# A change to a kernel

A Trainium2 kernel in raw Bass. Each change is traced through the code before it is run; then its result is given, and at the end why.

## The inputs

From the reference program:

~~~python
D_MODEL = 1024
BATCH = 1
SEQ = 512
DEPTH = 1
N_BRANCH = 4
BR_WIDTH = 512
CONV_K = 4
NORM_EPS = 1e-6
GDN_HEADS = 4
GDN_DK = 128
GDN_DV = 128
GDN_CHUNK = 64
GLA_HEADS = 4
GLA_DK = 64
GLA_DV = 128
GLA_LOWRANK = 16
GLA_GATE_NORMALIZER = 16.0
GLA_CHUNK = 64
SSD_HEADS = 8
SSD_HEADDIM = 64
SSD_STATE = 128
SSD_GROUPS = 2
SSD_CHUNK = 64
NSA_HEADS = 8
NSA_KV_HEADS = 2
NSA_HEADDIM = 64
CMP_BLOCK = 32
CMP_STRIDE = 16
SEL_BLOCK = 64
SEL_TOPK = 16
WINDOW = 512
NSA_QBLOCK = 64
FORCED_SCORE = 1e4
GDN_QK = GDN_HEADS * GDN_DK
GDN_V = GDN_HEADS * GDN_DV
GLA_K = GLA_HEADS * GLA_DK
GLA_V = GLA_HEADS * GLA_DV
SSD_INNER = SSD_HEADS * SSD_HEADDIM
SSD_BC = SSD_GROUPS * SSD_STATE
NSA_Q = NSA_HEADS * NSA_HEADDIM
NSA_KV = NSA_KV_HEADS * NSA_HEADDIM
D_IN = sum(w for _, w in IN_SPLITS)
F32 = jnp.float32
_first_inputs = first_inputs
_narrow_inputs = first_inputs
N_MEM = 256
ATTN_HEADS = 8
ATTN_HEAD_DIM = D_MODEL // 16
RET_HEADS = 4
RET_QK_DIM = D_MODEL // 16
def setup_inputs(seed=0):
    out = dict(first_inputs(seed))
    for name, value in second_inputs(seed + 1).items():
        if name != "x":
            out[name + "_2"] = value
    return out
def setup_inputs(seed=0):
    import zlib
    import numpy as np
    out = dict(_drawn_inputs(seed))
    spreads = {}
    factors = {'mem_2': 6.192,
     'norm_mix_w_2': 8.0,
     'attn_q_norm_w_2': 8.0,
     'attn_k_norm_w_2': 8.0,
     'ret_decay_f_2': 47.648,
     'ret_decay_b_2': 47.968,
     'ret_gn_w_2': 8.0,
     'norm_mem_w_2': 8.0,
     'norm_memkv_w_2': 8.0,
     'w_mq_2': 7.453,
     'w_mkv_2': 5.737,
     'mem_q_norm_w_2': 8.0,
     'mem_k_norm_w_2': 8.0,
     'w_mo_2': 5.932,
     'norm_moe_w_2': 8.0,
     'w_group_2': 3.023,
     'w_router_2': 2.929,
     'w_exp_gate_2': 2.768}
    for name, (base, spread) in spreads.items():
        noise = np.random.default_rng([zlib.crc32(name.encode()), seed]).standard_normal(out[name].shape)
        drawn = base * np.exp(spread * noise) if base else spread * noise
        out[name] = jnp.asarray(drawn.astype(out[name].dtype))
    for name, factor in factors.items():
        out[name] = (out[name] * factor).astype(out[name].dtype)
    return out
~~~

## The kernel

This version passes the check below. Parts that the changes do not touch are left out, as marked.

~~~python
import itertools
import math
from contextlib import ExitStack
import numpy as np
import concourse.bass as bass
from concourse import mybir
F32 = mybir.dt.float32
F32R = mybir.dt.float32r
I32 = mybir.dt.int32
U32 = mybir.dt.uint32
ALU = mybir.AluOpType
ACT = mybir.ActivationFunctionType
AX = mybir.AxisListType
P = 128
# ... lines 15 to 17 left out
NT = SEQ // P
# ... lines 19 to 37 left out
N_EXPERTS = 32
N_GROUPS = 4
FF = 512
SLOTS = 64
# ... lines 42 to 108 left out
    def up(self, by=1):
        self.n += by
        return self.sem, by
    def at(self, k):
        return self.sem, self.base + k
    def now(self):
        return self.sem, self.n
class Core:
# ... lines 117 to 140 left out
    def sb(self, stack, name, shape, dt=F32):
        self.uid += 1
        return stack.enter_context(self.nc.sbuf_tensor(f"{name}_{self.uid}", shape, dt))
    def ps(self, stack, name, shape=(P, SEQ), dt=F32):
        self.uid += 1
        return stack.enter_context(self.nc.psum_tensor(f"{name}_{self.uid}", list(shape), dt))
# ... lines 147 to 159 left out
def sum_of(nc, out, pairs):
    for n, (lhsT, rhs) in enumerate(pairs):
        last = nc.tensor.matmul(out, lhsT, rhs, start=(n == 0), stop=(n == len(pairs) - 1))
    return last
# ... lines 164 to 168 left out
def placed(core, name, offset, shape, dt=F32):
    core.uid += 1
    return core.nc.alloc_sbuf_tensor_at(f"{name}_{core.uid}", shape, dt, offset=core.work + offset)
class Dense:
    SLOTS, HIGHS, WIDTH = 3, 2, 3072
    def __init__(self, core, stack, units):
        self.core, self.units = core, units
        self.at = {name: n for n, (name, _) in enumerate(units)}
        self.ring = core.sb(stack, "unit_ring", [P, self.SLOTS, self.WIDTH])
        self.low = core.nc.alloc_sbuf_tensor_at("unit_low", [P, self.SLOTS, self.WIDTH], F32R,
                                                offset=core.nc.sbuf_base - self.SLOTS * self.WIDTH * 4)
        self.high = core.sb(stack, "unit_high", [P, self.HIGHS, self.WIDTH], F32R)
        self.tails = [core.nc.sbuf_base - (self.HIGHS - i) * self.WIDTH * 4 + 8 * KB for i in range(-self.SLOTS, self.HIGHS)]
        self.bank = [core.ps(stack, f"dense{b}") for b in range(2)]
# ... lines 183 to 188 left out
    def tail(self, i, name, shape, offset=0):
# ... lines 190 to 209 left out
        _, k, c = self.units[n][1][part]
# ... lines 211 to 227 left out
        now, self.pieces_left = self.pieces_left[:count], self.pieces_left[count:]
# ... lines 229 to 253 left out
    def fill(self, emit, after=None):
# ... lines 255 to 264 left out
    def channels(self, n, part, col, src, kd=KD, ntok=SEQ, after=None, chunks=None):
# ... lines 266 to 281 left out
    def channels_by_half(self, n, part, col, src, kd=KD, after=None, chunks=None):
# ... lines 283 to 369 left out
        _, token, b = bank_fill
        @self.core.section.vector
        def _(dve):
            dve.wait_ge(*token)
            read(dve, self.bank[b]).then_inc(*self.core.vfree.up())
# ... lines 375 to 377 left out
        _, token, b = bank_fill
        @self.core.section.scalar
        def _(act):
            act.wait_ge(*token)
            read(act, self.bank[b]).then_inc(*self.core.afree.up())
# ... lines 383 to 412 left out
        _, token, b = got
# ... lines 414 to 455 left out
def dense_z(core, ring, S, name, z, temps, halves=False):
# ... lines 457 to 514 left out
def dense_merge(core, ring, S, n, merged, temps, halves=False):
    nc = core.nc
    gated, added = core.sig("gate_tanh"), core.sig("branch_added")
    for i in range(4):
        unit = ring.at[f"merge{n}_{i}"]
        for c in range(2):
# ... lines 521 to 524 left out
            t, part = temps[:, gb], temps[:, 2 + gb]
# ... lines 526 to 545 left out
            if n:
                product, before = core.vfree.now(), S.pool_chunk.get(chunk)
                @core.section.gpsimd
                def _(pool):
# ... lines 550 to 552 left out
                    nc.gpsimd.tensor_tensor(merged[:, chunk, :], merged[:, chunk, :], part, ALU.add).then_inc(*added.up())
# ... lines 554 to 579 left out
def last_merge(core, ring, S, merged, held, temps):
# ... lines 581 to 586 left out
        _, token, b = ring.channels(unit, 0, chunk % 2 * P, S.hT)
        ring.round(3)
        at = b if chunk < 6 else None
        t, before = (temps[:, b], S.temp_free[b]) if chunk < 6 else (held[:, chunk - 4, :], held_free[chunk - 4])
# ... lines 591 to 601 left out
    def product(chunk):
        i = max(0, chunk // 2 - 1)
        unit = ring.at[f"merge3_branch{i}"]
        last = chunk in (3, 5, 7)
        _, token, b = ring.channels(unit, 0, (chunk if chunk < 4 else chunk % 2) * P, S.yT, kd=4, after=S.yT_ready)
# ... lines 607 to 609 left out
        part, part_free = temps[:, 2 + b], S.temp_free[2 + b]
        @core.section.vector
        def _(dve):
# ... lines 613 to 616 left out
            nc.vector.scalar_tensor_tensor(out=part, in0=t, scalar=1.0, in1=ring.bank[b][:], op0=ALU.add, op1=ALU.mult).then_inc(*core.vfree.up())
# ... lines 618 to 620 left out
        before = S.pool_chunk[chunk]
        @core.section.gpsimd
        def _(pool):
            pool.wait_ge(*taken)
            pool.wait_ge(*before)
            nc.gpsimd.tensor_tensor(merged[:, chunk, :], merged[:, chunk, :], part, ALU.add).then_inc(*added.up())
# ... lines 627 to 647 left out
def gdn_core(core, S, dec, y, qT, kT, vT, k, v, attnT, place, scratch):
    nc, ins, c = core.nc, core.ins, S.banks
    H, B = 4, 64
# ... lines 651 to 657 stand in the diff
    flat = [(qT[:, h, :], ("gdn_q%d" % (h // 2), h % 2)) for h in range(H)] + [(kT[:, h, :], ("gdn_k%d" % (h // 2), h % 2)) for h in range(H)]
    squared, summed = [], []
    def sum_squares(g):
        @section.tensor
        def _(pe):
            pe.wait_ge(*squared[g])
            S.take(pe, g % 2)
            nc.tensor.matmul(c[g % 2][:], core.ones, sq[:, g % 2, :], start=True, stop=True).then_inc(*products.up())
# ... lines 666 to 726 left out
            def _(act):
                act.wait_ge(*turned)
                nc.scalar.copy(dst, src).then_inc(*scalars.up())
# ... lines 730 to 732 left out
            def _(dve):
                dve.wait_ge(*turned)
                nc.vector.tensor_copy(dst, src).then_inc(*vectors.up())
# ... lines 736 to 749 left out
    def _(sp):
        at, _ = core.const_at["level0"]
        masks = ins["shape_constants"][:, at:at + 6 * P].rearrange("p (l n) -> p l n", n=P)
        for s in halves:
            sp.dma_start(level[s], masks[s, :, s]).then_inc(*core.dma.up(16))
            sp.dma_start(one_b[s], core.const("ident")[s, s]).then_inc(*core.dma.up(16))
    levels_landed = core.dma.now()
    scored, decayed = {}, {}
    def scores(t):
        rows, kk, qk = c[t % 2], c[2 + t % 2], c[4 + t % 2]
        tile = slice(t * P, (t + 1) * P)
        @section.tensor
        def _(pe):
            S.take(pe, t % 2, 2 + t % 2, 4 + t % 2)
            if t == 0:
# ... lines 765 to 771 stand in the diff
                last = nc.tensor.matmul(qk[:, h * P:(h + 1) * P], kT[:, h, tile], qT[:, h, tile], start=True, stop=True)
            last.then_inc(*products.up())
        got = products.now()
        dl, da, dq = (decays[t % 2][:, i, :] for i in range(3))
        before = decayed.get(t - 2)
        @section.vector
        def _(dve):
# ... lines 779 to 785 left out
            r, l, a = four(rows[:]), four(dl), four(da)
            link(nc.vector.tensor_tensor(l, strict[:].unsqueeze(1).to_broadcast([P, H, P]), r, ALU.subtract))
            link(nc.vector.tensor_tensor(a, causal[:].unsqueeze(1).to_broadcast([P, H, P]), r, ALU.add))
            link(nc.vector.tensor_tensor(l, l, hb(cum, t), ALU.add))
            nc.vector.tensor_tensor(a, a, hb(cum, t), ALU.subtract).then_inc(*vectors.up())
        spread = vectors.now()
        @section.scalar
        def _(act):
# ... lines 794 to 798 left out
            nc.scalar.activation(dq, rows[:], ACT.Exp).then_inc(*scalars.up())
# ... lines 800 to 802 left out
        def _(pool):
            q, l = qT[:, :, tile], four(dl)
            pool.wait_ge(*exped)
            nc.gpsimd.tensor_tensor(l, l, hb(beta, t), ALU.mult).then_inc(*pools.up())
# ... lines 807 to 810 left out
        dl, da, _ = (decays[t % 2][:, i, :] for i in range(3))
# ... lines 812 to 893 left out
    def update(j):
        lvl, t = jobs[j]
        @section.vector
        def _(dve):
            if lvl == 0:
# ... lines 899 to 902 left out
                nc.vector.tensor_tensor(invT_b[:, t], ones, first[j % 2], ALU.subtract).then_inc(*vectors.up())
# ... lines 904 to 906 left out
            if lvl < LEVELS - 1:
                nc.vector.tensor_tensor(invT_b[:, t], invT_b[:, t], second[j % 2], ALU.subtract)
                nc.vector.tensor_tensor(inv_b[:, t], inv_b[:, t], third[j % 2], ALU.subtract).then_inc(*vectors.up())
# ... lines 910 to 913 left out
            nc.vector.tensor_tensor(inv_b[s, t], inv_b[s, t], third[j % 2][s], ALU.subtract).then_inc(*vectors.up())
# ... lines 915 to 941 left out
        def _(dve):
            dve.wait_ge(*twice[j])
            nc.vector.memset(four(invT[:, t, :])[halves[1], :, halves[0]], 0.0)
            nc.vector.tensor_scalar(four(invT[:, t, :])[0:B, :, B:P], second[j % 2][0:B], -1.0, None, ALU.mult).then_inc(*vectors.up())
# ... lines 946 to 1006 left out
        def _(act):
            act.wait_ge(*solved[t])
            nc.scalar.copy(u[:, t, :], c[t % 2][:])
            nc.scalar.copy(wT[:, t, :], c[2 + t % 2][:]).then_inc(*scalars.up())
# ... lines 1011 to 1015 left out
    def _(dve):
        nc.vector.memset(state[:], 0.0).then_inc(*vectors.up())
# ... lines 1018 to 1029 left out
        read = products.now()
        @section.vector
        def _(dve):
            dve.wait_ge(*read)
            nc.vector.tensor_tensor(new[:, t % 2, :], u[:, t, :], c[4][:], ALU.subtract).then_inc(*vectors.up())
# ... lines 1035 to 1058 left out
        def _(act):
            act.wait_ge(*stepped)
            nc.scalar.copy(y[:, t, :], c[t % 2][:]).then_inc(*scalars.up())
# ... lines 1062 to 1068 left out
    before = S.reduced.get(t - 2)
    @core.section.scalar
    def _(act):
        act.wait_ge(*S.y_tile[t])
        if before:
            act.wait_ge(*before)
        nc.scalar.activation(sq, y[:, t, :], ACT.Square).then_inc(*scalars.up())
    squared = scalars.now()
    @core.section.vector
    def _(dve):
        dve.wait_ge(*squared)
        nc.vector.tensor_reduce(S.head_sums[:, t * 4:(t + 1) * 4], sq.rearrange("p (h w) -> p h w", h=4), AX.X, ALU.add
                                ).then_inc(*vectors.up())
    S.reduced[t] = vectors.now()
def finish_branch(core, S, y, z, place, gain, heads, eps, banks, ahead=False):
    nc, c = core.nc, S.banks
    section = core.section
# ... lines 1086 to 1115 left out
    def _(act):
        act.wait_ge(*summed)
        f = 1.0 if heads == 1 else 4.0
        nc.scalar.activation(sums, sums, ACT.Sqrt, scale=f / width, bias=eps[:, 0:1]).then_inc(*scalars.up())
    rooted = scalars.now()
    @section.vector
    def _(dve):
        dve.wait_ge(*rooted)
        nc.vector.reciprocal(sums, sums).then_inc(*vectors.up())
# ... lines 1125 to 1174 left out
        def _(dve):
            dve.wait_ge(*high)
            nc.vector.tensor_tensor(yT[:, 1, :, tile], src, yT[:, 0, :, tile], ALU.subtract).then_inc(*vectors.up())
# ... lines 1178 to 1185 left out
    section = core.section
# ... lines 1187 to 1198 left out
        def _(dve):
            dve.wait_ge(*got)
            nc.vector.tensor_tensor(gk[:, t, :], c[b][:, 0:256], b_gk[:], ALU.add).then_inc(*vectors.up())
# ... lines 1202 to 1205 left out
    def _(act):
        link = linker(act, core.achain)
        act.wait_ge(*added)
        link(nc.scalar.activation(mag[:], gk[:], ACT.Abs))
        nc.scalar.activation(mag[:], mag[:], ACT.Exp, scale=-1.0).then_inc(*scalars.up())
# ... lines 1211 to 1213 left out
    def _(act):
        act.wait_ge(*exped)
        nc.scalar.activation(mag[:], mag[:], ACT.Ln, bias=core.one[:, 0:1]).then_inc(*scalars.up())
    logged = scalars.now()
    @section.vector
    def _(dve):
        link = linker(dve, core.vchain)
        dve.wait_ge(*logged)
        link(nc.vector.scalar_tensor_tensor(out=gk[:], in0=gk[:], scalar=0.0, in1=mag[:], op0=ALU.min, op1=ALU.subtract))
        nc.vector.tensor_scalar(gk[:], gk[:], 1.0 / 16.0, None, ALU.mult).then_inc(*vectors.up())
    S.gk_ready = vectors.now()
    yield
def gla_core(core, S, y, qk, v, gk, place):
    nc, c = core.nc, S.banks
    H, DK, DV = 4, 64, 128
    section = core.section
# ... lines 1230 to 1235 left out
    dec = place("state_decay", 92 * KB + 3584 + 2048, [DK, NT * H])
# ... lines 1237 to 1241 left out
    def _(sp):
        for token in S.core_done:
            sp.wait_ge(*token)
        for i, name in enumerate(names):
            sp.dma_start(mats[:, i, :], core.const(name)).then_inc(*core.dma.up(16))
    landed = core.dma.now()
    @section.vector
    def _(dve):
        for token in S.core_done:
            dve.wait_ge(*token)
        nc.vector.memset(state[:], 0.0).then_inc(*vectors.up())
# ... lines 1253 to 1264 left out
    def _(act):
        for token in S.core_done:
            act.wait_ge(*token)
        act.wait_ge(*summed)
        nc.scalar.activation(dec[:], c[0][0:DK, 0:NT * H], ACT.Exp).then_inc(*scalars.up())
# ... lines 1270 to 1318 left out
                def _(act):
                    act.wait_ge(*got)
                    nc.scalar.copy(facT[:, n, :], c[b][0:DK, :]).then_inc(*scalars.up())
# ... lines 1322 to 1324 left out
                def _(dve):
                    dve.wait_ge(*got)
                    nc.vector.tensor_copy(facT[:, n, :], c[b][0:DK, :]).then_inc(*vectors.up())
# ... lines 1328 to 1392 left out
def ssd_core(core, S, dec, skip, y, x, Bt, bT, cT, place):
    nc, c = core.nc, S.banks
    H, HD = 8, 64
    section = core.section
    products, vectors, scalars = (core.sig(f"core_{n}") for n in ("products", "vectors", "scalars"))
    pools = core.sig("core_pools")
    decay = [place("decay", (72 + 4 * i) * KB, [P, H, P]) for i in range(2)]
    xdt = [place("x_dt", (80 + 2 * i) * KB, [P, SEQ]) for i in range(2)]
# ... lines 1401 to 1407 stand in the diff
    @section.vector
    def _(dve):
        for token in before:
            dve.wait_ge(*token)
        nc.vector.memset(state[:], 0.0).then_inc(*vectors.up())
    moved = vectors.now()
    stepped, weighed, ended = {}, {}, {}
    def scores(t):
        tile = slice(t * P, (t + 1) * P)
        @section.tensor
        def _(pe):
            S.take(pe, 0, 1, 2)
# ... lines 1420 to 1427 stand in the diff
        got = products.now()
        d = decay[t % 2]
        @section.vector
        def _(dve):
# ... lines 1432 to 1435 left out
            for half in range(2):
                link(nc.vector.tensor_tensor(d[:, 4 * half:4 * half + 4, :], c[half][:].rearrange("p (h c) -> p h c", h=4),
                                             causal[:].unsqueeze(1).to_broadcast([P, 4, P]), ALU.add))
            nc.vector.tensor_tensor(d[:], d[:], hb(cum, t, P), ALU.subtract).then_inc(*vectors.up())
        spread = S.bank_free[0] = S.bank_free[1] = vectors.now()
        @section.scalar
        def _(act):
            act.wait_ge(*spread)
            nc.scalar.activation(d[:], d[:], ACT.Exp).then_inc(*scalars.up())
        exped = scalars.now()
        @section.gpsimd
        def _(pool):
# ... lines 1448 to 1455 left out
            nc.gpsimd.tensor_tensor(per(xend[t % 2][:]), per(xdt[t % 2][:]), hb(e_rest, t, HD), ALU.mult).then_inc(*pools.up())
# ... lines 1457 to 1465 left out
    def outputs(t, moved):
# ... lines 1467 to 1492 left out
        def _(dve):
# ... lines 1494 to 1504 left out
            nc.vector.tensor_tensor(y[:, t, :], y[:, t, :], part[:], ALU.add).then_inc(*vectors.up())
# ... lines 1506 to 1518 left out
def dense_gla(core, ring, S, qk, v, names, halves=False):
# ... lines 1520 to 1538 left out
    nc, bank = core.nc, S.banks[5]
# ... lines 1540 to 1549 left out
    def _(act):
        act.wait_ge(*turned)
        nc.scalar.copy(dst, bank[:].rearrange("p (t n) -> p t n", t=NT)).then_inc(*scalars.up())
    S.bank_free[5] = scalars.now()
    return turned, scalars.now()
def dense_ssd_x(core, ring, S, x, xT, taps, bias, temps):
    def turn(chunk):
        name, c = f"ssd_x{chunk // 2}", chunk % 2
        S.conv_out_free[("ssd_x1", "ssd_b")[chunk // 2], c], S.ssd_x_ready = turn_chunk(
            core, S, xT[:, c, :], S.chunk[name, c], x[:, :, chunk * P:(chunk + 1) * P])
    chunk = 0
    for i in range(2):
        for _ in dense_conv(core, ring, S, f"ssd_x{i}", taps, bias, 2 * i, lambda c: xT[:, c, :], temps, False):
# ... lines 1563 to 1567 left out
def dense_ssd_bc(core, ring, S, Bt, bT, cT, taps, bias, temps):
    def turn(g):
        _, S.ssd_ready = turn_chunk(core, S, bT[:, g, :], S.chunk["ssd_b", g], Bt[:, :, g * P:(g + 1) * P])
    for c, _ in enumerate(dense_conv(core, ring, S, "ssd_b", taps, bias, 4, lambda c: bT[:, c, :], temps, False)):
# ... lines 1572 to 1575 left out
    for _ in dense_conv(core, ring, S, "ssd_c", taps, bias, 6, lambda c: cT[:, c, :], temps, False):
# ... lines 1577 to 1632 left out
    section = core.section
# ... lines 1634 to 1658 left out
    def _(act):
        act.wait_ge(*got)
        nc.scalar.copy(pb[:], c[0][0:HD, 0:2]).then_inc(*scalars.up())
# ... lines 1662 to 1693 left out
    def _(dve):
        dve.wait_ge(*got)
        nc.vector.tensor_copy(kcmpT[:, 0:N_CMP], c[2][:, 0:N_CMP])
        nc.vector.tensor_copy(vcmp[0:N_CMP], c[3][0:N_CMP, 0:P].rearrange("p (g d) -> p g d", g=2)).then_inc(*vectors.up())
    S.bank_free[2] = S.bank_free[3] = S.compressed = vectors.now()
    yield
def nsa_attention(core, S, z, gates, qT, ksT, kwT, vs, vw, kcmpT, vcmp, place):
    nc, c = core.nc, S.banks
    HD = 64
    section = core.section
# ... lines 1704 to 1802 left out
    def turn(j, pe):
# ... lines 1804 to 1816 left out
    def keep(j, act):
        for f, heads in enumerate(fills[j], first_fill[j]):
# ... lines 1819 to 1821 left out
            cols, rows = len(heads) * chunks[j] * P, min(P, jobs[j]["n"])
            nc.scalar.copy(prT[0:rows, f % 4, 0:cols], t_bank[f % 2][0:rows, 0:cols]).then_inc(*turned.up())
            keep_token[f] = turned.now()
    def mix(j, pe):
# ... lines 1826 to 1834 left out
        for k in range(count):
            for i, half in enumerate(halves):
                f, at = place_of(j, i)
                rows, v = jobs[j]["v"][i][k]
# ... lines 1839 to 1851 left out
    for j in range(n + 3):
        if j < n and j % 12 == 0 and 2 <= j // 12 + 1 < 4 and j:
            tables(j // 12 + 1)
        @section.tensor
# ... lines 1856 to 1865 stand in the diff
                if j < n:
                    maximum(j, i, dve)
            if 1 <= j < n + 1:
# ... lines 1869 to 1872 left out
        def _(act):
            if j < n:
                exponentials(j, act)
            if 2 <= j < n + 2:
                keep(j - 2, act)
# ... lines 1878 to 1885 left out
def sparse_channels(core, S, y):
    nc, section = core.nc, core.section
    vectors, scalars = core.sig("core_vectors"), core.sig("core_scalars")
    for h in range(4):
        @section.scalar
        def _(act):
            act.wait_ge(*S.gated[h])
            act.wait_ge(*S.yT_free)
            nc.scalar.copy(S.yT[:, 0, h, :], y[:, h, :]).then_inc(*scalars.up())
        high = scalars.now()
        @section.vector
        def _(dve):
            dve.wait_ge(*high)
            nc.vector.tensor_tensor(S.yT[:, 1, h, :], y[:, h, :], S.yT[:, 0, h, :], ALU.subtract).then_inc(*vectors.up())
    S.yT_ready = vectors.now()
def small_chain(core, ring, S, w_small, w_pair, smallT, small, gkT, head_par, dec, temp):
    nc, c = core.nc, S.banks
    section = core.section
    products, vectors, scalars = (core.sig(f"core_{n}") for n in ("products", "vectors", "scalars"))
    rate, dt, cum, e_cum, e_rest, e_total, beta, gates = (dec[n] for n in ("rate", "dt", "cum", "e_cum", "e_rest", "e_total", "beta", "gates"))
    @section.scalar
    def _(act):
        act.wait_ge(*S.small_landed)
        nc.scalar.copy(w_pair[:, 0], w_small[:]).then_inc(*scalars.up())
    rounded = scalars.now()
    @section.vector
    def _(dve):
        dve.wait_ge(*rounded)
        nc.vector.tensor_tensor(w_pair[:, 1], w_small[:], w_pair[:, 0], ALU.subtract).then_inc(*vectors.up())
# ... lines 1915 to 1958 left out
    def _(act):
        act.wait_ge(*exped)
        nc.scalar.activation(e[:], e[:], ACT.Ln, bias=core.one[:, 0:1]).then_inc(*scalars.up())
    logged = scalars.now()
    @section.vector
    def _(dve):
        link = linker(dve, core.vchain)
        dve.wait_ge(*logged)
        nc.vector.tensor_scalar(beta[:], beta[:], 0.5, 0.5, ALU.mult, ALU.add)
        nc.vector.tensor_scalar(gates[:], gates[:], 0.5, 0.5, ALU.mult, ALU.add)
        link(nc.vector.scalar_tensor_tensor(out=dt[:], in0=x[:], scalar=0.0, in1=e[:], op0=ALU.max, op1=ALU.add))
# ... lines 1970 to 1975 stand in the diff
    @section.tensor
    def _(pe):
        S.take(pe, 4)
        pe.wait_ge(*rated)
        nc.tensor.matmul(c[4][:, 0:n], core.upto, flat(rate), start=True, stop=True)
        nc.tensor.matmul(c[4][:, n:2 * n], core.ones, flat(rate), start=True, stop=True).then_inc(*products.up())
    summed = products.now()
    @section.vector
    def _(dve):
# ... lines 1985 to 1995 stand in the diff
    S.bank_free[4] = S.decays_ready = scalars.now()
    yield
def first_norm(core, ring, S, x, gain, hT, place):
    nc = core.nc
    section = core.section
# ... lines 2001 to 2007 left out
        def _(act):
            act.wait_ge(*S.x_landed[t])
            nc.scalar.activation(junk[t][:], x[:, t, :], ACT.Square, accum_out=rs[:, t:t + 1]).then_inc(*scalars.up())
# ... lines 2011 to 2013 left out
        def _(dve):
            dve.wait_ge(*S.x_landed[t])
            nc.vector.tensor_tensor_reduce(junk[t][:], x[:, t, :], x[:, t, :], 1.0, 0.0, ALU.mult, ALU.add, rs[:, t:t + 1]
                                           ).then_inc(*vectors.up())
# ... lines 2018 to 2028 left out
        def _(dve):
            dve.wait_ge(*rooted[t])
            nc.vector.reciprocal(rs[:, t:t + 1], rs[:, t:t + 1]).then_inc(*vectors.up())
# ... lines 2032 to 2034 left out
        def _(dve):
            dve.wait_ge(*inverted[t])
            nc.vector.tensor_scalar(x[:, t, :], x[:, t, :], rs[:, t:t + 1], None, ALU.mult).then_inc(*vectors.up())
# ... lines 2038 to 2040 left out
        def _(act):
            act.wait_ge(*inverted[t])
            nc.scalar.mul(x[:, t, :], x[:, t, :], rs[:, t:t + 1]).then_inc(*scalars.up())
        scaled[t] = scalars.now()
    @section.scalar
    def _(act):
        nc.scalar.preload_act_table_set(SQRT)
# ... lines 2048 to 2076 left out
    def keep_chunk(k):
# ... lines 2078 to 2085 left out
        def _(dve):
            dve.wait_ge(*high)
            nc.vector.scalar_tensor_tensor(out=hT[:, 1, k, :], in0=banks[k][:], scalar=gain[:, k:k + 1], in1=hT[:, 0, k, :],
                                           op0=ALU.mult, op1=ALU.subtract).then_inc(*vectors.up())
# ... lines 2090 to 2098 left out
def split_merged(core, S, merged, k):
    nc, section, hT = core.nc, core.section, S.hT
    vectors, scalars = core.sig("core_vectors"), core.sig("core_scalars")
    @section.scalar
    def _(act):
        if k == 0:
            act.wait_ge(*S.last_gate)
        act.wait_ge(*S.merged_chunk[k])
        nc.scalar.mul(hT[:, 0, k, :], merged[:, k, :], 0.5).then_inc(*scalars.up())
    high = scalars.now()
    @section.vector
    def _(dve):
        dve.wait_ge(*high)
        nc.vector.scalar_tensor_tensor(out=hT[:, 1, k, :], in0=merged[:, k, :], scalar=0.5, in1=hT[:, 0, k, :],
                                       op0=ALU.mult, op1=ALU.subtract).then_inc(*vectors.up())
    S.split[k] = vectors.now()
def output_projection(core, ring, S, x, xin, gain_row, w_high, w_low, temps, turn_memory, mem_keys, load_mix_gain):
    nc = core.nc
    section = core.section
# ... lines 2118 to 2122 left out
    part = S.out_part
# ... lines 2124 to 2126 left out
    def _(sp):
        sp.wait_ge(*split[KD - 1])
        for t in range(NT):
            sp.dma_start(x[:, t, :], xin[:, t, :]).then_inc(*S.x_sems[t].up(16))
# ... lines 2131 to 2152 left out
    def residual(t):
# ... lines 2154 to 2164 left out
        def _(dve):
            dve.wait_ge(*squared)
            nc.vector.tensor_tensor(sums[:, 0:1], sums[:, 0:1], sums[:, 1:2], ALU.add).then_inc(*vectors.up())
        summed = vectors.now()
        @section.scalar
        def _(act):
            act.wait_ge(*summed)
            nc.scalar.activation(sums[:, 0:1], sums[:, 0:1], ACT.Sqrt, scale=1.0 / D, bias=core.eps[:, 0:1]).then_inc(*scalars.up())
# ... lines 2173 to 2192 left out
        def _(dve):
            dve.wait_ge(*again[t])
            nc.vector.tensor_tensor(x[:, t, :], x[:, t, :], part[:], ALU.add).then_inc(*vectors.up())
# ... lines 2196 to 2199 left out
    def turn(t):
        turned[t] = turn_rows(core, S, S.normed_rows[:, t % 2, :], ready[t], hT, slice(t * P, (t + 1) * P), (2 * (t % 2), 2 * (t % 2) + 1),
                              [done[t, 1]])
# ... lines 2203 to 2214 left out
    turn(2)
    next(mem_keys)
    turn(3)
# ... lines 2218 to 2220 left out
def blocks(core, x, xin, route, route_landed):
    nc, ins = core.nc, core.ins
# ... lines 2223 to 2230 stand in the diff
    S.causal = core.sb(st, "causal", [P, P])
    head_gain = {n: core.sb(st, n, [P, w]) for n, w in (("onorm_b", P), ("onorm_c", SEQ))}
    assert nc.sbuf_base >= core.route_end
    S.head_sums = core.sb(st, "head_sums", [P, 22])
    S.hT = hT = core.sb(st, "hT", [P, 2, KD, SEQ], F32R)
    ring = Dense(core, st, dense_units(ins) + dense_units_two(ins))
    S.banks = [core.ps(st, f"core{b}") for b in range(6)]
    temps = core.sb(st, "dense_temps", [P, 4, SEQ])
    core.sb(st, "block_one_work", [P, WORK // 4])
    core.work = nc.sbuf_base - WORK
    experts = ExpertRing(core, nc.sbuf_base)
    place = lambda name, offset, shape, dt=F32: placed(core, name, offset, shape, dt)
    def scratch(name, offset, shape):
        core.uid += 1
        return nc.alloc_sbuf_tensor_at(f"{name}_{core.uid}", shape, F32, offset=core.x_at + offset)
# ... lines 2246 to 2259 left out
        core.section = section
# ... lines 2261 to 2263 left out
            def _(sp):
                for dst, src in pairs:
                    sp.dma_start(dst, src).then_inc(*landed.up(16))
# ... lines 2267 to 2276 left out
        def _(sp):
            for t in range(NT):
                sp.dma_start(x[:, t, :], xin[:, t, :]).then_inc(*S.x_sems[t].up(16))
# ... lines 2280 to 2303 left out
        def _(dve):
            dve.wait_ge(*S.sums_landed)
# ... lines 2306 to 2369 left out
        for i, _ in enumerate(finish):
# ... lines 2371 to 2374 left out
        for i, _ in enumerate(linear):
# ... lines 2376 to 2393 left out
        for i, _ in enumerate(finish):
# ... lines 2395 to 2415 left out
        for i, _ in enumerate(finish):
# ... lines 2417 to 2437 left out
        def _(sp):
            for i in range(4):
                sp.dma_start(w_raw[:, 2 * i:2 * i + 2, :], w_out[:, 2 * i:2 * i + 2, :]).then_inc(*S.x_sems[i].up(16))
# ... lines 2441 to 2459 left out
            def _(act):
                act.wait_ge(*w_landed[k // 2])
                nc.scalar.copy(w_high(k)[:, cols], w_raw[:, k, cols]).then_inc(*ring.rounded.up())
# ... lines 2463 to 2465 left out
                def _(dve):
                    dve.wait_ge(*rounded)
                    nc.vector.tensor_tensor(w_low[:, k, cols], w_raw[:, k, cols], w_high(k)[:, cols], ALU.subtract).then_inc(*rest_by_vector.up())
# ... lines 2469 to 2471 left out
                def _(pool):
                    pool.wait_ge(*rounded)
                    nc.gpsimd.tensor_tensor(w_low[:, k, cols], w_raw[:, k, cols], w_high(k)[:, cols], ALU.subtract).then_inc(*ring.split.up())
# ... lines 2475 to 2503 left out
    def _(eng):
        for token in tokens:
            eng.wait_ge(*token)
def run(steps):
    for _ in steps:
        pass
def weave(steps, fills, counts):
    for i, _ in enumerate(steps):
        for _ in range(counts[i] if i < len(counts) else 0):
# ... lines 2513 to 2527 left out
    section = core.section
# ... lines 2529 to 2548 left out
def turn_rows(core, S, rows, ready, dst, tile, banks, dst_free=()):
    nc, c = core.nc, S.banks
    section = core.section
# ... lines 2552 to 2572 left out
        def _(dve):
            dve.wait_ge(*high)
            nc.vector.tensor_tensor(dst[:, 1, ks, tile], src, dst[:, 0, ks, tile], ALU.subtract).then_inc(*vectors.up())
# ... lines 2576 to 2583 left out
    bank, turned, b = ring.fill(emit, after=ready)
# ... lines 2585 to 2587 left out
    section = core.section
# ... lines 2589 to 2591 left out
    def _(act):
        act.wait_ge(*ready)
        act.wait_ge(*free)
        nc.scalar.copy(dst[:, 0, k, :], bank[:]).then_inc(*high_done.up())
    high = high_done.now()
    @section.vector
    def _(dve):
        dve.wait_ge(*high)
        nc.vector.tensor_tensor(dst[:, 1, k, :], bank[:], dst[:, 0, k, :], ALU.subtract).then_inc(*low_done.up())
# ... lines 2601 to 2636 left out
def dense_channels(core, ring, S, name, units, out, scale=None, src=None, chunks=None, between=None):
# ... lines 2638 to 2667 left out
class TurnedRows:
# ... lines 2669 to 2671 left out
    def __getitem__(self, at):
        _, part, k, cols = at
        return self.low[k][:, cols] if part else self.high[:, k, cols]
def turn_unit(core, S, x, rows, gain, gain_landed, i, done):
    nc, section = core.nc, core.section
# ... lines 2677 to 2708 left out
    nc, section = core.nc, core.section
# ... lines 2710 to 2722 left out
    def _(dve):
        dve.wait_ge(*summed)
        nc.vector.tensor_scalar(terms[:], sums[:], EPS / D, EPS * EPS, ALU.mult, ALU.add).then_inc(*vectors.up())
# ... lines 2726 to 2743 left out
    section = core.section
# ... lines 2745 to 2749 left out
        def _(pe):
            pe.wait_ge(*squared[g])
            S.take(pe, g % 2)
            sum_of(nc, c[g % 2][:, 0:width], [(ones, sq[g % 2][:, i, 0:width]) for i in range(len(groups[g]))]).then_inc(*products.up())
        summed.append(products.now())
        @section.scalar
        def _(act):
            act.wait_ge(*summed[g])
            nc.scalar.copy(inv[:, g, 0:width], c[g % 2][:, 0:width]).then_inc(*scalars.up())
# ... lines 2759 to 2800 left out
    section = core.section
# ... lines 2802 to 2812 left out
    def _(dve):
        link = linker(dve, core.vchain)
        dve.wait_ge(*logged)
        link(nc.vector.scalar_tensor_tensor(out=lg[:], in0=lg[:], scalar=0.0, in1=mag[:], op0=ALU.min, op1=ALU.subtract))
# ... lines 2817 to 2826 left out
        def _(act):
            act.wait_ge(*spread)
            nc.scalar.activation(decays[h][:], decays[h][:], ACT.Exp).then_inc(*scalars.up())
# ... lines 2830 to 2833 left out
    section = core.section
# ... lines 2835 to 2937 left out
    section = core.section
# ... lines 2939 to 2972 left out
def mixer_attention(core, S, qT, kT, v, tables, sc, pr, prT, neg, sums, inv):
    nc, c = core.nc, S.banks
    HD = 64
    section = core.section
# ... lines 2977 to 3035 left out
    def turn(j, pe):
# ... lines 3037 to 3075 left out
    for j in range(n + 4):
        if j < n and j % 4 == 0 and 1 <= j // 4 < 3:
            fetch(j // 4 + 1)
        @section.tensor
# ... lines 3080 to 3089 stand in the diff
                if j < n:
                    maximum(j, i, dve)
            if 1 <= j < n + 1:
# ... lines 3093 to 3110 left out
    section = core.section
# ... lines 3112 to 3154 left out
def memory_attention(core, S, qT, kT, roots, pr, prT, neg, sums, inv, top):
    nc, c = core.nc, S.banks
    section = core.section
# ... lines 3158 to 3161 left out
    def scores(j, pe):
# ... lines 3163 to 3168 left out
        sum_of(nc, c[j % 2][:, 0:N_MEM], [(qT[:, 2 * h + i, t * P:(t + 1) * P], kT[:, 2 * h + i, :]) for i in range(2)]).then_inc(*scored.up())
# ... lines 3170 to 3195 left out
    def turn(j, pe):
# ... lines 3197 to 3239 left out
        bank, mixed, b = ring.fill(emit, after=S.mem_turned_in[h])
        ring.free[b] = split_chunk(core, S, bank, mixed, S.hT, 2 * h + i)
    S.mem_mixed[h] = mixed
def block_two(core, ring, S, x, place, load, temps, mem_keys, memT, kT_mem, route, route_landed, experts):
    nc, ins, section = core.nc, core.ins, core.section
# ... lines 3245 to 3290 left out
    for _ in range(5):
# ... lines 3292 to 3305 left out
    for i, _ in enumerate(attention):
# ... lines 3307 to 3325 left out
    def _(sp):
        load_route_weights(core, route, route_landed, sp)
    rows = TurnedRows(place)
    turn = lambda i, done: turn_unit(core, S, x, rows, mem_gain, gain_landed, i, done)
# ... lines 3330 to 3343 left out
    def _(act):
        nc.scalar.preload_act_table_set(LOG_AND_EXP)
    def attend(count):
        for _ in range(count):
            next(jobs)
    for _ in range(4):
# ... lines 3350 to 3376 left out
    def _(sp):
        for n, token in enumerate((values_done, values_done, S.mem_scored, S.mem_scored, S.mem_jobs_turned)):
            sp.wait_ge(*token)
            experts.load(sp, n)
    memory_output(core, ring, S, x, [S.chunk["turned", k] for k in range(KD)], route, route_landed, experts.x_parts)
    experts.logits = S.banks[0]
def memory_output(core, ring, S, x, chunks, route, route_landed, x_parts):
    nc, c, section, tail = core.nc, S.banks, core.section, ring.tail
# ... lines 3385 to 3399 left out
    def turn(i, f):
# ... lines 3401 to 3481 left out
    def _(act):
        act.wait_ge(*summed_of[2])
        nc.scalar.copy(partial[0:36, :], sums_bank[0:36, :]).then_inc(*kept.up())
# ... lines 3485 to 3502 left out
def expert_layout():
# ... lines 3504 to 3519 left out
    upto = [{e: reader[:n + 1].count(e) for e in "av"} for n in range(len(order))]
# ... lines 3521 to 3528 left out
ROUTE_CONSTANTS = ("group_slots", "below", "expert_first", "expert_halves", "group_ids", "minus_row")
class ExpertRing:
    SLOTS = 7
    ORDER = (0, 3, 1, 4, 6, 7, 8)
    def __init__(self, core, end):
        self.core = core
# ... lines 3535 to 3545 left out
    def item(self, n):
        p, i = n // 6, n % 6
        kind = ("gate", "up", "gate", "up", "down", "down")[i]
        part = i % 2 if kind == "down" else i // 2
        width = D if kind == "down" else FF
        rows = 2 * P if kind == "down" else 4 * P
# ... lines 3552 to 3560 left out
    def load_half(self, sp, n, half):
# ... lines 3562 to 3564 left out
        rows = slice(half * k, (half + 1) * k)
# ... lines 3566 to 3568 left out
def moe(core, x, gain, part_gain, route, route_landed, experts):
    nc, ins = core.nc, core.ins
    st = ExitStack()
    sb = lambda n, s, dt=F32: core.sb(st, n, s, dt)
    E, S = N_EXPERTS, SLOTS
    PAIRS, GROUPS, RING = E // 2, E // 8, experts.SLOTS
    ITEMS = 6 * PAIRS
    order, place, reader, upto = expert_layout()
# ... lines 3577 to 3599 left out
    cnt, more, over = sb("cnt", [E, 1]), sb("more", [E, 8]), sb("over", [E, 1])
# ... lines 3601 to 3623 left out
    def wait_read(eng, job):
        n = place[job]
        eng.wait_ge(*(side_a if reader[n] == "a" else side_v).at(upto[n][reader[n]]))
# ... lines 3627 to 3647 left out
    def rank_tokens(pe):
# ... lines 3649 to 3655 left out
        nc.tensor.matmul(side[2][:, 3 * E:NT * E], ones_r, both_r[:, 0:E], start=False, stop=True).then_inc(*ranked.up())
# ... lines 3657 to 3687 left out
    def expand(pe, p, i, halves=(0, 1)):
        n, g, q, part = 6 * p + i, p // 4, p % 4, i // 2
        bank = up_bank if i % 2 else gate_bank
        view, _ = item(n)
        for half in halves:
            if i % 2 == 0:
                wait_read(pe, ("gather", g, 4 * part + 2 * half + 1))
# ... lines 3695 to 3720 left out
        view, _ = item(n)
# ... lines 3722 to 3727 left out
    def scatter(pe, p, i):
# ... lines 3729 to 3734 left out
        rows = pickT[:, p % 2, t * P:(t + 1) * P]
        cols = slice(h * SEQ, (h + 1) * SEQ)
        nc.tensor.matmul(side_bank(job)[:], rows, y_hi[:, cols], start=True, stop=False)
        nc.tensor.matmul(side_bank(job)[:], rows, y_lo[:, cols], start=False, stop=True).then_inc(*filled.up())
    def account_sums(pe, step):
        job = ("account", step, 0)
        pe_wait_side(pe, job)
        bank = side_bank(job)
        if step == 1:
            last = sum_of(nc, bank[0:E, 0:1], [(picked2[:, c, t * E:(t + 1) * E], core.ones[:, 0:1]) for c in range(2) for t in range(NT)])
        elif step == 2:
            pe.wait_ge(*counted.at(1))
            nc.tensor.matmul(bank[:, 0:E], over[:, 0:1].to_broadcast([E, P]), route["below"][0:E, 0:E], start=True, stop=True)
            last = nc.tensor.matmul(bank[0:E, E:E + 1], core.upto[0:E, 0:E], over[:], start=True, stop=True)
        else:
            pe.wait_ge(*based.at(1))
            nc.tensor.matmul(bank[0:1, 0:N_OVER], core.ones[0:E, 0:1], ended[:], start=True, stop=True)
            last = nc.tensor.matmul(bank[0:1, N_OVER:N_OVER + 1], core.ones[0:E, 0:1], over[:], start=True, stop=True)
        last.then_inc(*filled.up())
# ... lines 3754 to 3782 left out
    def choose_experts(dve, link):
# ... lines 3784 to 3809 left out
        nc.vector.tensor_reduce(rs[:], route["sums"][:].rearrange("p (t i) -> p t i", t=NT), AX.X, ALU.add).then_inc(*totalled.up())
# ... lines 3811 to 3847 left out
    def gate_tokens(dve, link):
# ... lines 3849 to 3853 left out
        nc.vector.tensor_tensor(gates[:], gates[:], rs[:].unsqueeze(1).to_broadcast([P, 2, NT]), ALU.mult).then_inc(*gates_s.up())
# ... lines 3855 to 3875 left out
    def rest_of_rows(dve, p, h):
# ... lines 3877 to 3880 left out
        nc.vector.tensor_tensor(y_lo[:, cols], row_bank[h][:], y_hi[:, cols], ALU.subtract).then_inc(*split.up())
# ... lines 3882 to 3888 left out
    def account(dve, link, step):
        job = ("account", step, 0)
        bank = side_bank(job)
        wait_filled(dve, job)
        if step == 1:
            nc.vector.tensor_scalar(cnt[:], bank[0:E, 0:1], float(S - CAP), None, ALU.add).then_inc(*side_v.up())
            wait_read(dve, job)
            link(nc.vector.tensor_scalar(more[:], group_slots[0:E, 1:9], float(S), cnt[:, 0:1], ALU.mult, ALU.is_lt))
            nc.vector.tensor_reduce(over[:], more[:], AX.X, ALU.add).then_inc(*counted.up())
        elif step == 2:
            link(nc.vector.tensor_copy(incl[:], bank[0:E, E:E + 1]))
            nc.vector.tensor_scalar(ended[:], group_slots[0:E, 0:N_OVER], incl[:, 0:1], None, ALU.is_ge).then_inc(*based.up())
            nc.vector.tensor_scalar(later[:], bank[:, 0:E], float(S), float(S * E - CAP), ALU.mult, ALU.add).then_inc(*side_v.up())
# ... lines 3902 to 3940 left out
    def spill_products(pe, o):
# ... lines 3942 to 3958 left out
        for kind, bank, done in (("gate", gate_bank, s_gate), ("up", up_bank, s_up)):
# ... lines 3960 to 3978 left out
        for i in range(2 * NT):
# ... lines 3980 to 3982 left out
            rows = pickT[:, 0, t * P:(t + 1) * P]
# ... lines 3984 to 4027 left out
    with core.block() as block:
# ... lines 4029 to 4103 left out
        def _(act):
            act.wait_ge(*route_landed.now())
            nc.scalar.copy(ones_r, core.ones).then_inc(*constants_r.up())
            nc.scalar.copy(below_r, route["below"][:]).then_inc(*constants_r.up())
            nc.scalar.copy(halves_r, route["expert_halves"][:]).then_inc(*constants_r.up())
# ... lines 4109 to 4192 left out
    st.close()
def build_program(nc, ins, out):
    core = Core(nc, ins, out)
    core.const_at = CONST_AT
    top = ExitStack()
# ... lines 4198 to 4203 stand in the diff
    x = core.sb(top, "x", [P, NT, D])
    core.x_at = nc.sbuf_base - NT * D * 4
    start = at = nc.sbuf_base
    def late(name, shape):
        nonlocal at
        out = nc.alloc_sbuf_tensor_at(name, shape, F32, offset=at)
        at += -(-4 * math.prod(shape[1:]) // 32) * 32
        return out
    route = {n: late(f"route_{n}", [P, CONST_AT[n][1]]) for n in ROUTE_CONSTANTS}
    route["w"], gains = late("w_route", [P, KD, 36]), late("moe_gains", [P, 2, KD])
    route["gains"], route["sums"] = gains, late("route_sums", [P, 4 * NT])
    core.route_end = at
    route_landed = core.sig("route_weights_landed")
    experts = blocks(core, x, ins["x"][0].rearrange("(t p) d -> p t d", p=P), route, route_landed)
    core.sb(top, "route_space", [P, (at - start) // 4])
    moe(core, x, gains[:, 0, :], gains[:, 1, :], route, route_landed, experts)
CONST_AT, CONSTANTS = shape_constants()
# ... lines 4221 to 4258 left out
~~~

## The check

Each version is built for the chip and then run in the instruction-level simulator with its race detector on. The run must end, and the outputs must be finite and agree with the reference within bounds. A version can fail by a data race, a semaphore race, a deadlock, NaN or inf, wrong values, a read of memory that it has not written, or a refusal by the build. The simulator fills memory that was never written with NaN and refuses most reads of bytes that still belong to an earlier tile.

## Change 1, to the kernel above

~~~diff
--- before.py
+++ after.py
@@ -651,7 +651,7 @@
     halves = (slice(0, B), slice(B, P))
     section = core.section
     products, vectors, scalars, pools = (core.sig(f"core_{n}") for n in ("products", "vectors", "scalars", "pools"))
-    cum, e_cum, e_rest, e_total, rate, beta = (dec[n] for n in ("cum", "e_cum", "e_rest", "e_total", "rate", "beta"))
+    cum, e_cum, e_rest, e_total, beta = (dec[n] for n in ("cum", "e_cum", "e_rest", "e_total", "beta"))
     four = lambda ap: ap.rearrange("p (h c) -> p h c", h=H)
     hb = lambda ap, t: ap[:, t, 0:H].unsqueeze(2).to_broadcast([P, H, P])
     sq, inv = place("squares", 0, [P, 2, SEQ]), scratch("norms", 0, [P, 8, SEQ])
@@ -765,7 +765,8 @@
                 pe.wait_ge(*normed[-1])
                 pe.wait_ge(*S.decays_ready)
             for h in range(H):
-                nc.tensor.matmul(rows[:, h * P:(h + 1) * P], rate[:, t, h:h + 1].to_broadcast([P, P]), core.upto, start=True, stop=True)
+                sum_of(nc, rows[:, h * P:(h + 1) * P], [(dec[part][:, t, h:h + 1].to_broadcast([P, P]), core.upto_rounded[:])
+                                                        for part in ("rate_high", "rate_low")])
             for h in range(H):
                 nc.tensor.matmul(kk[:, h * P:(h + 1) * P], kT[:, h, tile], kT[:, h, tile], start=True, stop=True)
             for h in range(H):
@@ -1401,7 +1402,7 @@
     xend = [place("x_end", (84 + 2 * i) * KB, [P, SEQ]) for i in range(2)]
     state, part = place("state", 92 * KB, [P, SEQ]), place("part", 94 * KB, [P, SEQ])
     causal = S.causal
-    cum, e_cum, e_rest, e_total, rate, dt = (dec[k] for k in ("cum", "e_cum", "e_rest", "e_total", "rate", "dt"))
+    cum, e_cum, e_rest, e_total, dt = (dec[k] for k in ("cum", "e_cum", "e_rest", "e_total", "dt"))
     hb = lambda ap, t, w: ap[:, t, 4:12].unsqueeze(2).to_broadcast([P, H, w])
     per = lambda ap: ap.rearrange("p (h c) -> p h c", h=H)
     before = S.core_done
@@ -1420,8 +1421,8 @@
             if t == 0:
                 pe.wait_ge(*S.ssd_ready)
             for h in range(H):
-                nc.tensor.matmul(c[h // 4][:, (h % 4) * P:(h % 4 + 1) * P], rate[:, t, 4 + h:5 + h].to_broadcast([P, P]), core.upto,
-                                 start=True, stop=True)
+                sum_of(nc, c[h // 4][:, (h % 4) * P:(h % 4 + 1) * P], [(dec[part][:, t, 4 + h:5 + h].to_broadcast([P, P]), core.upto_rounded[:])
+                                                                       for part in ("rate_high", "rate_low")])
             for g in range(2):
                 last = nc.tensor.matmul(c[2][:, g * P:(g + 1) * P], bT[:, g, tile], cT[:, g, tile], start=True, stop=True)
             last.then_inc(*products.up())
@@ -1856,10 +1857,10 @@
         def _(pe):
             if j < n:
                 scores(j, pe)
+            if 2 <= j < n + 2:
+                turn(j - 2, pe)
             if 3 <= j < n + 3:
                 mix(j - 3, pe)
-            if 2 <= j < n + 2:
-                turn(j - 2, pe)
         @section.vector
         def _(dve):
             for i in range(2):
@@ -1970,6 +1971,11 @@
         link(nc.vector.tensor_tensor(rate[:], dt[:], a[:].unsqueeze(1).to_broadcast([P, NT, 12]), ALU.mult))
         nc.vector.tensor_scalar(rate[:], rate[:], -1.0, None, ALU.mult).then_inc(*vectors.up())
     rated = vectors.now()
+    @section.scalar
+    def _(act):
+        act.wait_ge(*rated)
+        nc.scalar.copy(dec["rate_high"][:], rate[:]).then_inc(*scalars.up())
+    rate_rounded = scalars.now()
     yield
     n = NT * 12
     flat = lambda ap: ap[:].rearrange("p t h -> p (t h)")
@@ -1985,11 +1991,14 @@
         link = linker(dve, core.vchain)
         dve.wait_ge(*summed)
         link(nc.vector.tensor_copy(flat(cum), c[4][:, 0:n]))
+        dve.wait_ge(*rate_rounded)
+        nc.vector.tensor_tensor(dec["rate_low"][:], rate[:], dec["rate_high"][:], ALU.subtract)
         nc.vector.tensor_tensor(flat(e_rest), c[4][:, n:2 * n], flat(cum), ALU.subtract).then_inc(*vectors.up())
     spread = vectors.now()
     @section.scalar
     def _(act):
         act.wait_ge(*spread)
+        nc.scalar.copy(core.upto_rounded[:], core.upto)
         nc.scalar.activation(e_rest[:], e_rest[:], ACT.Exp)
         nc.scalar.activation(e_cum[:], cum[:], ACT.Exp)
         nc.scalar.activation(flat(e_total), c[4][:, n:2 * n], ACT.Exp).then_inc(*scalars.up())
@@ -2223,8 +2232,11 @@
     st = ExitStack()
     S = Progress()
     w_in = ins["w_in"][0].rearrange("(k p) n -> p k n", p=P)
+    rate_at = nc.sbuf_base
     dec = {n: core.sb(st, n, [P, NT, w]) for n, w in (("rate", 12), ("dt", 12), ("cum", 12), ("e_cum", 12),
                                                       ("e_rest", 12), ("e_total", 12), ("beta", 4), ("gates", 24))}
+    dec["rate_high"] = core.sb(st, "rate_high", [P, NT, 12], F32R)
+    dec["rate_low"] = nc.alloc_sbuf_tensor_at("rate_low", [P, NT, 12], F32R, offset=rate_at)
     small_of = {n: core.sb(st, n, s) for n, s in (
         ("conv_a", [P, 12, 4]), ("conv_c", [P, 8, 4]), ("conv_bias_c", [P, 8]), ("d_skip_c", [P, 8]))}
     head_par = core.sb(st, "head_parameters", [P, 24])
@@ -3080,10 +3092,10 @@
         def _(pe):
             if j < n:
                 scores(j, pe)
+            if 3 <= j < n + 3:
+                turn(j - 3, pe)
             if 4 <= j < n + 4:
                 mix(j - 4, pe)
-            if 3 <= j < n + 3:
-                turn(j - 3, pe)
         @section.vector
         def _(dve):
             for i in range(2):
@@ -4198,6 +4210,7 @@
     ident = core.sb(top, "ident", [P, P])
     ones = core.sb(top, "ones", [P, P])
     upto_m = core.sb(top, "upto", [P, P])
+    core.upto_rounded = nc.alloc_sbuf_tensor_at("upto_rounded", [P, P], F32R, offset=nc.sbuf_base - 4 * P)
     few = core.sb(top, "few", [P, 4])
     core.ident, core.ones, core.upto, core.eps, core.eps4, core.gn_eps, core.one = (
         ident[:], ones[:], upto_m[:]) + tuple(few[:, i:i + 1] for i in range(4))
~~~

### Trace

1. Hunks in order.
   - `gdn_core` drops `rate` from its unpacking.
   - Its row matmuls become a two-term `sum_of` over `rate_high` and `rate_low` against `core.upto_rounded`, in `rows = c[t % 2]`.
   - `ssd_core` gets the same two edits, on banks 0 and 1.
   - The sparse attention loop issues `turn(j - 2)` before `mix(j - 3)` on PE.
   - `small_chain` adds an ACT copy into `rate_high`, a DVE subtraction into `rate_low`, and an ACT copy into `upto_rounded`.
   - `blocks` allocates `rate_high` (192 bytes) and places `rate_low` at `rate_at`.
   - The mixer attention loop issues `turn(j - 3)` before `mix(j - 4)`.
   - `build_program` places `upto_rounded` at `nc.sbuf_base - 4 * P`.

2. Is `rate` still used under a dropped name? The printed users in both cores were the replaced matmuls, and `rate` stays in `small_chain`'s unpacking. The omitted bodies cannot be checked for another use.

3. Where do the aliases lie? `upto` is [128,128] fp32, 512 bytes per partition, and 4 * 128 = 512. The offset is taken before `few` is allocated, so `upto_rounded` covers exactly `upto`. `rate_at` is taken just before the comprehension whose first entry is `"rate"`, 4 * 12 * 4 = 192 bytes. Could alignment move `rate` up from `rate_at`? The base there is the end of `x`, 16384 bytes long, and `x_at` is computed from that end, so an aligned start of `x` leaves an aligned end. `rate_low` covers `rate` exactly.

4. Producer of `rate_high`: DVE writes `rate` and increments `vectors`; ACT does `act.wait_ge(*rated)`, then the copy with `scalars.up()`. `rate_rounded = scalars.now()` is taken after it. Later ACT tokens also come from `now()`, so the extra count shifts no printed constant.

5. Overwriting `rate` with `rate_low`: who still reads the old bytes? PE reads `flat(rate)` in the two matmuls ending in `products.up()`, and DVE waits `summed`. The Trainium skill's TensorE page says matmuls complete in program order, so the increment on the second covers both. ACT's read is covered by `dve.wait_ge(*rate_rounded)`. The DVE instruction itself reads and writes each element at one address, with no shift. The page on VectorE warns of partial overlaps in two-port modes; this is exact overlap, and `tensor_tensor` has no such mode.

6. Neighbours on DVE: `link(...tensor_copy(flat(cum)...))` precedes, and the `e_rest` subtraction that reads `cum` follows it with the linked order kept. The new instruction has no increment of its own; `e_rest` after it carries `vectors.up()`. VectorE is a strict FIFO, so `spread` covers `rate_low` too. `e_rest` does not read `rate_low`, so no unguarded read-after-write appears between them.

7. ACT: after `spread` it copies `upto` onto itself as F32R. Does PE still read `upto`? The reader printed is the `core.upto` matmul, whose completion passes through `summed` and `spread`. ACT sees the landed constant by the same path, because that matmul had to wait for it. The following three activations touch other bytes, and the last carries the increment named `S.decays_ready`. PE in `gdn_core` waits it at `t == 0` before the first `upto_rounded` read. Whether an omitted PE block reads `core.upto` in that window is not shown; the printed readers, such as `account_sums`, come much later.

8. Values. `upto` holds zeros and ones by its use as a prefix sum, exact after rounding, so later fp32 readers see the same numbers. `rate_high + rate_low` restores `rate` to nearly fp32, since the rest is small. `cum` still comes from the unrounded fp32 product, and `rows - cum` differs only by that tiny residue before the exponential. Finite and close.

9. PSUM groups. For h = 0, term 0 has `start=True`, term 1 accumulates with `stop=True`; then h = 1 starts and clears the bank's bits. The h = 0 group is finished by then and its data stays. For h = 3 likewise. In `ssd_core`, h = 0..3 go to bank 0 and 4..7 to bank 1, each pair closed before the next. No two groups are open together.

10. Legality. Both operands of each matmul are F32R, each written under that dtype by ACT or DVE. The stationary operand has a step of 0 over 128 columns, as the fp32 one had; the Trainium skill does not say that F32R forbids it. The shape is [128,128] against [128,128].

11. Does SSD read `rate_high` ordered? Its printed PE wait at t = 0 is `ssd_ready`. If the PE queue has already passed the `decays_ready` wait in `gdn_core`, the order holds, and `before = S.core_done` suggests the cores follow one another. The sequence of branches is in omitted lines.

12. Swap in sparse attention: can `turn(j - 2)` wait for something only `mix(j - 3)` releases? `t_bank[f % 2]` needs the keep of fill f - 2, and `prT[:, f % 4]` needs the mix of fill f - 4. With SEQ 512 there are at most 4 chunks per head, and two heads make at most two fills of 512 columns.
    - At j = 2, `turn(0)` makes at most fills 0 and 1, all slots free.
    - At j = 3, `turn(1)` makes at most two fills and needs at most the keeps of job 0, done by ACT in trip 2; then `mix(0)` runs.
    - At j = 4, `turn(2)` makes at most two fills, needing keeps of job 1 or before, from ACT trip 3 or before; `keep(2)` then needs at most `mix(0)`, issued at j = 3.
    - At j = n + 2, only `mix(n - 1)` remains.
    
    No cycle. The token dictionary entry `keep_token[f - 2]` also exists before the turn is traced. The wait lines inside `turn` and `mix` are omitted.

13. Mixer loop: same shape, one trip later. `turn(j - 3)` depends on keeps of job j - 4 or before, traced in trip j - 1; its release of `prT` lies with mixes of jobs before that. At j = 3 the first turn has nothing ahead, and at j = n + 3 only the mix runs. No cycle under the same two-fill bound; its fill sizes are not printed.

14. Space. Growth is 192 bytes. `assert nc.sbuf_base >= core.route_end` only gets easier. `core.work` and `x_at` derive from the base, so aliases move together. The full total cannot be formed because `WORK` is omitted.

15. Weighing: every new write has a token chain from its last reader and to its first reader. The riskiest access is the in-place `rate_low` write over `rate`, closed by `dve.wait_ge(*summed)` together with `dve.wait_ge(*rate_rounded)`. Remaining doubts are an unseen `upto` or `rate` reader, the zero-step F32R operand, and unseen slot waits in the swapped loops. The forecast is a pass.

Verdict before the run: it passes the check (chance of passing: 83 in 100).

### Result

The version read memory that it had not written, or went out of bounds.

~~~text
RuntimeError: Attempt to read data for sbuf tensor upto_3 (id: 8) accessed memory that's potentially conflicting with
  - upto_rounded_49 (line 4213, 
~~~

## Trying a fix

The message, cut after "line 4213, ", says a read through fp32 `upto_3` touched bytes also belonging to `upto_rounded_49`; 4213 is the latter's allocation. `upto` takes 128 * 4 = 512 bytes per partition, and the offset `nc.sbuf_base - 4 * P` puts `upto_rounded` on all of them. After the ACT copy in `small_chain`, the bytes belong to the F32R tensor. Equal values do not make a later read through `core.upto` legal; `account_sums` step 2 is one such printed read. The failing reader is not named. A repair must keep both versions readable. Separate storage covers likely left-out readers too, whereas changing printed readers would not. Placed after `head_sums`, it stays outside the range guarded by `core.route_end`. `rate_low` shares bytes too, but no later printed read of `rate` remains.

~~~diff
--- before.py
+++ after.py
@@ -2245,4 +2245,5 @@
     assert nc.sbuf_base >= core.route_end
     S.head_sums = core.sb(st, "head_sums", [P, 22])
+    core.upto_rounded = core.sb(st, "upto_rounded", [P, P], F32R)
     S.hT = hT = core.sb(st, "hT", [P, 2, KD, SEQ], F32R)
     ring = Dense(core, st, dense_units(ins) + dense_units_two(ins))
@@ -4211,5 +4212,4 @@
     ones = core.sb(top, "ones", [P, P])
     upto_m = core.sb(top, "upto", [P, P])
-    core.upto_rounded = nc.alloc_sbuf_tensor_at("upto_rounded", [P, P], F32R, offset=nc.sbuf_base - 4 * P)
     few = core.sb(top, "few", [P, 4])
     core.ident, core.ones, core.upto, core.eps, core.eps4, core.gn_eps, core.one = (
~~~

The copy no longer writes the bytes of `upto`, so its later fp32 reads stay legal; the existing tokens still order the copy before both cores read it. Block one grows by 512 bytes. With `WORK` likely near 98 KB, the printed allocations sum to about 221 KiB, so 224 KiB should hold them, but the omitted `WORK` is the main risk. A hidden later read of `rate` or an unseen wait in the swapped loops could show next. A pass is favoured. Chance of passing: 77 in 100.

The patched version was refused by the build.

~~~text
AssertionError: ran out of SBUF while allocating tensor block_one_work_37 (dt.float32[128, 25600]); need 102400B, have 101888B (base=127456, top=229344)
  line 4270, in kernel: build_program(nc, ins, out)
  line 4230, in build_program: experts = blocks(core, x, ins["x"][0].rearrange("(t p) d -> p t d", p=P), route, route_landed)
  line 2252, in blocks: core.sb(st, "block_one_work", [P, WORK // 4])
  line 143, in sb: return stack.enter_context(self.nc.sbuf_tensor(f"{name}_{self.uid}", shape, dt))
~~~

### A second try, on top of the first

The run does not refute the shared-bytes cause, but the patch fell short. Separate storage moved `block_one_work` to base 127456. It needs 102400 bytes and 229344 - 127456 = 101888 remain, exactly 512 short: the size of the added tile. Without it the base is 126944 and nothing is left over, so another resident tile cannot fit. The placement over `upto` must return. Then the ACT copy in `small_chain` leaves those bytes with `upto_rounded`, while `account_sums` step 2 in `moe` reads them through `core.upto`. A repair can write `core.upto` again after the rounded readers in `gdn_core` and `ssd_core`, before that read. The first ACT block of `moe` does so, copying from `upto_rounded`; zeros and ones survive exactly. That no left-out reader comes between is only likely.

~~~diff
--- before.py
+++ after.py
@@ -2245,5 +2245,4 @@
     assert nc.sbuf_base >= core.route_end
     S.head_sums = core.sb(st, "head_sums", [P, 22])
-    core.upto_rounded = core.sb(st, "upto_rounded", [P, P], F32R)
     S.hT = hT = core.sb(st, "hT", [P, 2, KD, SEQ], F32R)
     ring = Dense(core, st, dense_units(ins) + dense_units_two(ins))
@@ -4117,4 +4116,5 @@
         def _(act):
             act.wait_ge(*route_landed.now())
+            nc.scalar.copy(core.upto, core.upto_rounded[:])
             nc.scalar.copy(ones_r, core.ones).then_inc(*constants_r.up())
             nc.scalar.copy(below_r, route["below"][:]).then_inc(*constants_r.up())
@@ -4212,4 +4212,5 @@
     ones = core.sb(top, "ones", [P, P])
     upto_m = core.sb(top, "upto", [P, P])
+    core.upto_rounded = nc.alloc_sbuf_tensor_at("upto_rounded", [P, P], F32R, offset=nc.sbuf_base - 4 * P)
     few = core.sb(top, "few", [P, 4])
     core.ident, core.ones, core.upto, core.eps, core.eps4, core.gn_eps, core.one = (
~~~

Block one returns to the size that just fits, and `account_sums` finds `core.upto` freshly written. The copy precedes the counted copy into `ones_r` on ACT, and PE likely waits for that before ranking and accounting, so no count changes. The main risk is a left-out fp32 reader between `small_chain` and `moe`, for instance in the gated linear branch, which would give the first message again. A hidden wait fault is less likely. A pass is somewhat favoured. Chance of passing: 66 in 100.

The patched version passed the check.

The patched version passes but was not run on a chip. The patch only quiets the check: one extra ACT copy rewrites `upto` with the numbers that it already holds, so no value changes; no part of the change is given up. That no left-out reader of `upto` comes between the copy in `small_chain` and this one was a guess, now borne out. That PE waits for the new copy before `account_sums` reads `core.upto` rests on left-out lines; the race detector reported nothing there. The first forecast guessed `WORK` "near 98 KB"; it is 102400 bytes. Its sum of "about 221 KiB" was too low as well: with the added tile, block one would have ended at 127456 + 102400 = 229856, past the limit of 229344. "A repair must keep both versions readable" and "must return" overstate: this patch restores one in turn, and dead bytes elsewhere were not ruled out.

## Why change 1 failed

The rule comes from the check: in most reads, bytes may be read only under the tensor that wrote them last. Before the change no printed line of the kernel rewrote the constant with another tensor's data. Since a copy in `moe` suffices, the refused read comes after it, and the only printed one there is in `account_sums`.

Only the checker objects, as far as the code shows: zeros and ones survive rounding, so a chip would read the same numbers (not run).

The trace in hindsight. Step 7 went wrong. It asked who still reads `core.upto` only "in that window", and set the deciding reader aside with "the printed readers, such as `account_sums`, come much later". Later is the faulty side of the overwrite. Step 8's "later fp32 readers see the same numbers" is true of the values, but does not answer the check's stated refusal of bytes that belong to another tile. Step 3 had already found that the two tensors cover the same bytes, so setting that reader against the copy in `small_chain` would have shown the failure.

Step 15 then listed only "an unseen `upto` or `rate` reader" as a doubt on this point, though step 7 had cited a printed one. Its claim that every new write is chained from its last reader is false for `upto_rounded`, because a reader of `upto` follows the write. The swapped loops and `rate_low` stand untouched in the patched version, so they were not the cause.

To carry over. When a change lays a new tensor over a live constant, search the whole kernel for reads of the old name that come after a write of the new one with no write of the old one in between. Equal values do not excuse such a read under this checker.
